# Two-layer mLSTM and stick-breaking attention stack with product-key expert layers

A Trainium2 kernel in Tile, and a series of changes to it. Each change is traced through the code, then its result is given.

The kernel keeps the residual of 512 tokens by 1024 features in eight SBUF tiles `x[k]` and passes it through an mLSTM block, a stick-breaking attention block and a product-key expert block `peer(l)`. Large matmuls split each operand into a high and a low fp32r part and accumulate three products per k-tile in PSUM. The modulation columns `mod[:, j]` come from `ada`, whose steps wait in `background` and are run a few at a time by `tick` between other work. In `peer`, 384 tokens are served by a dense sweep over 128 rows of experts with gates staged in DRAM, while the first 128 tokens fetch their expert rows by indirect DMA. Tile orders the engines from the recorded reads and writes, with some instructions pinned by `keep_in_program_order` or manual schedules.

## The inputs

The reference program's inputs, by name, type and shape:

~~~text
x: float32 [1, 512, 1024]
c: float32 [1, 1024]
ada_w: float32 [2, 1024, 6144]
ada_b: float32 [2, 6144]
norm_mix_g: float32 [2, 1024]
norm_ffn_g: float32 [2, 1024]
ma_w_in: float32 [1, 1024, 3088]
ma_conv_w: float32 [1, 4, 1024]
ma_b_if: float32 [1, 16]
ma_hnorm_g: float32 [1, 8, 128]
ma_w_out: float32 [1, 1024, 1024]
kv_ada_w: float32 [1024, 2048]
kv_ada_b: float32 [2048]
kv_norm_g: float32 [1024]
kv_w: float32 [1024, 2048]
k_norm_g: float32 [64]
sb_w_q: float32 [1, 1024, 1024]
sb_q_norm_g: float32 [1, 64]
sb_w_out: float32 [1, 1024, 1024]
peer_w_q: float32 [2, 1024, 2048]
peer_sub_keys: float32 [2, 2, 128, 128]
peer_u: float32 [2, 16384, 1024]
peer_v: float32 [2, 16384, 1024]
~~~

## The kernel

This version passes the check below. Parts that the changes do not touch are left out, as marked.

~~~python
from contextlib import ExitStack
import concourse.bass as bass
import concourse.tile as tile
from concourse import mybir
from concourse.masks import make_identity
F32 = mybir.dt.float32
F32R = mybir.dt.float32r
F16 = mybir.dt.float16
I32 = mybir.dt.int32
U32 = mybir.dt.uint32
AF = mybir.ActivationFunctionType
OP = mybir.AluOpType
AX = mybir.AxisListType
PSUM = bass.MemoryType.PSUM
DRAM = bass.MemoryType.DRAM
D = 1024
T = 512
KD = D // 128
EPS = 1e-6
NA = 128
LAYERS = 2
NGT = 1
ND = T - 128 * NGT
T0 = T - ND
NSUB = ND // 32
NGRP = NA // 4
GROW = NSUB * 128 + 32
NPRE = 68
RCHUNK = 2.0
KEEP = (4, 4)
DEPTH = 3
SHARE = (1, 3)
GSTEP = (6, 5, 4, 3, 2)
HLB = 3
CHUNK = 8
ROWS8 = ((0, 0), (0, 8), (1, 0), (2, 0))
NB4 = 13
NCAND = 8 * len(ROWS8) + 4 * NB4
GSCALE = 16384.0
MAGIC = 12582912.0
NEG = -3.0e38
TAP = None
def body(tc, nc, A, ctx):
    V, S, G, PE = nc.vector, nc.scalar, nc.gpsimd, nc.tensor
    const = ctx.enter_context(tc.tile_pool(name="const", bufs=1))
    xp = ctx.enter_context(tc.tile_pool(name="xp", bufs=1))
    wp = ctx.enter_context(tc.tile_pool(name="wp", bufs=3))
    dram = ctx.enter_context(tc.tile_pool(name="dram", bufs=1, space=DRAM))
    psA = ctx.enter_context(tc.tile_pool(name="psA", bufs=2, space=PSUM))
    def pp():
        return psA.tile([128, 512], F32, name="pp")
    cc = const.tile([128, KD], F32, name="cc")
    nc.sync.dma_start(cc, A["c"])
    csil = const.tile([128, KD], F32, name="csil")
    S.activation(csil, cc, AF.Silu)
    adab = const.tile([128, 14, KD], F32, name="adab")
    nc.sync.dma_start(adab[:, 0:12], A["ada_b"])
    nc.sync.dma_start(adab[:, 12:14], A["kv_ada_b"])
    mod = const.tile([128, 14, KD], F32, name="mod")
    gn = const.tile([128, 5, KD], F32, name="gn")
    nc.sync.dma_start(gn, A["gains"])
    geff = const.tile([128, 5, KD], F32, name="geff")
    ones = const.tile([128, 128], F32, name="ones")
    V.memset(ones, 1.0)
    eps = const.tile([128, 1], F32, name="eps")
    V.memset(eps, EPS)
    rt = const.tile([128, 4], F32, name="rt")
    scrap = const.tile([128, 1], F32, name="scrap")
    ident = const.tile([128, 128], F32, name="ident")
    make_identity(nc, ident)
    x = [xp.tile([128, T], F32, name=f"x{k}") for k in range(KD)]
    def hpair(pool):
        return [[pool.tile([128, T], F32R, name=f"h{a}{k}", bufs=1) for k in range(KD)] for a in "hl"]
    background = []
    def tick(n):
        for _ in range(min(n, len(background))):
            load, run = background.pop(0)
            load()
            for ahead, _ in background[:2]:
                ahead()
            run()
    def split(hi, lo, src, eng):
        S.copy(hi, src)
        eng.tensor_tensor(lo, src, hi.bitcast(F32), op=OP.subtract)
    def wload(ap, eng):
        raw = wp.tile([128, 1024], F32, name="wraw")
        nc.sync.dma_start(raw, ap)
        hi = wp.tile([128, 1024], F32R, name="whi", bufs=HLB)
        lo = wp.tile([128, 1024], F32R, name="wlo", bufs=HLB)
        split(hi, lo, raw, eng)
        return hi, lo
    def proj(ps, w, h, t0=0):
        (hi, lo), (hh, hl) = w, h
        n = 0
        for k in range(KD):
            ws = slice(k * 128, (k + 1) * 128)
            for a, b in ((hi, hh), (hi, hl), (lo, hh)):
                PE.matmul(ps, a[:, ws], b[k][:, t0:T], start=n == 0, stop=n == 3 * KD - 1)
                n += 1
    def proj_v(ap, vt, pool, h, ticks=0):
        hh, hl = h
        for half in range(2):
            pv = [pool.tile([128, 512], F32, name=f"pv{t}", bufs=1) for t in range(4)]
            for kk in range(4):
                hi, lo = wload(ap[half, kk], G)
                tick(ticks)
                for k2 in range(2):
                    k = 2 * kk + k2
                    ws = slice(k2 * 512, (k2 + 1) * 512)
                    for t in range(4):
                        ts = slice(t * 128, (t + 1) * 128)
                        for i, (a, b) in enumerate(((hh, hi), (hh, lo), (hl, hi))):
                            PE.matmul(pv[t], a[k][:, ts], b[:, ws], start=k == 0 and i == 0, stop=k == KD - 1 and i == 2)
            for t in range(4):
                S.copy(vt[t][:, half * 512:(half + 1) * 512], pv[t])
    def ada(j, ap, pool, ring=None, flush=False):
        def start():
            acc[j] = pool.tile([128, 1024], F32, name="acc", bufs=2)
        raw = {}
        def load(k):
            if k not in raw:
                raw[k] = ring[k % len(ring)] if ring else pool.tile([128, 1024], F32, name="araw", bufs=3)
                nc.sync.dma_start(raw[k], ap[k])
        def part(k):
            if k == 0:
                first = V.tensor_scalar(acc[j], raw[k], csil[:, 0:1], None, op0=OP.mult)
                if j in (2, 8):
                    tc.keep_in_program_order(first)
            else:
                V.scalar_tensor_tensor(acc[j], raw[k], csil[:, k:k + 1], acc[j], op0=OP.mult, op1=OP.add)
        def end():
            ps = pp()
            for k in range(KD):
                PE.matmul(ps[:, k:k + 1], acc[j][:, k * 128:(k + 1) * 128], ones[:, 0:1], start=True, stop=True)
            V.tensor_tensor(mod[:, j], ps[:, 0:KD], adab[:, j], op=OP.add)
            if j in scale_of:
                gain(scale_of[j], j)
        def step(k):
            def run():
                if k == 0:
                    start()
                part(k)
                if k == KD - 1:
                    ends.append(end)
                if ends and (k == 5 or k == KD - 1 and flush):
                    ends.pop(0)()
            return lambda: load(k), run
        return [step(k) for k in range(KD)]
    acc, sums, ends = {}, {}, []
    scale_of = {1: 0, 4: 1, 7: 2, 10: 3, 13: 4}
    def gain(i, j):
        V.scalar_tensor_tensor(geff[:, i], mod[:, j], 1.0, gn[:, i], op0=OP.add, op1=OP.mult)
    def square(ss, k, pool, eng=None):
        if k == 0 and eng:
            sums[0] = pool.tile([128, T], F32, name="sqs", bufs=1)
            S.activation(sums[0], x[k], AF.Square)
            return
        sq = pool.tile([128, T], F32, name="sq", bufs=2)
        S.activation(sq, x[k], AF.Square)
        if eng and k < KD - 2:
            eng.tensor_tensor(sums[0], sums[0], sq, op=OP.add)
            return
        for a in ([sums[0]] if eng and k == KD - 2 else []) + [sq]:
            for t in range(4):
                PE.matmul(ss[:, t:t + 1], a[:, t * 128:(t + 1) * 128], ones[:, 0:1],
                          start=t == 0 and a is (sums[0] if eng else sq) and k == (KD - 2 if eng else 0),
                          stop=k == KD - 1 and t == 3)
    def sqrt_ahead():
        tc.keep_in_program_order(S.activation(scrap, eps, AF.Sqrt))
    def rstd(ss, pin=False):
        S.activation(rt, ss[:, 0:4], AF.Sqrt, bias=eps, scale=1.0 / D)
        r = V.reciprocal(rt, rt)
        if pin:
            tc.keep_in_program_order(r)
    def across(pool):
        pr = pp()
        for t in range(4):
            PE.matmul(pr[:, t * 128:(t + 1) * 128], rt[:, t:t + 1].to_broadcast([128, 128]), ident, start=True, stop=True)
        rr = pool.tile([128, T], F32, name="rr", bufs=1)
        V.tensor_copy(rr, pr)
        return rr
    def in_order():
        return tc.manual_schedule(engines={nc.vector.engine, nc.scalar.engine, nc.gpsimd.engine})
    def scaled(i, k, xa):
        tc.keep_in_program_order(S.activation(xa[k], x[k], AF.Copy, scale=geff[:, i, k:k + 1]))
    def modulate(h, rr, i, xa, j, pool):
        for k in range(KD):
            u = pool.tile([128, T], F32, name="u", bufs=2)
            if k % 2:
                G.tensor_tensor(u, xa[k], rr, op=OP.mult)
            else:
                V.scalar_tensor_tensor(u, x[k], geff[:, i, k:k + 1], rr, op0=OP.mult, op1=OP.mult)
            sh = mod[:, j, k:k + 1]
            S.activation(h[0][k], u, AF.Identity, bias=sh)
            V.scalar_tensor_tensor(h[1][k], u, sh, h[0][k].bitcast(F32), op0=OP.add, op1=OP.subtract)
    def ada_of(l, j, pool, ring=None, flush=False):
        return ada(l * 6 + j, A["ada_w"][l, j], pool, ring, flush)
    def residual(e, ps, j):
        V.scalar_tensor_tensor(x[e], ps, mod[:, j, e:e + 1], x[e], op0=OP.mult, op1=OP.add)
    def out_proj(ap, j, h, pool, ticks=0):
        with tc.tile_pool(name="ss", bufs=1, space=PSUM) as sp:
            ss = sp.tile([128, 512], F32, name="ss")
            for e in range(KD):
                w = wload(ap[e], G)
                tick(ticks)
                ps = pp()
                proj(ps, w, h)
                residual(e, ps, j)
                square(ss, e, pool, G)
                if e == KD - 3:
                    sqrt_ahead()
            rstd(ss)
    def mlstm():
        with ExitStack() as st:
            keep = st.enter_context(tc.tile_pool(name="ml", bufs=1))
            s1 = st.enter_context(ExitStack())
            hin = s1.enter_context(tc.tile_pool(name="mlh", bufs=1))
            qk = [keep.tile([128, T], F32, name=f"qk{e}") for e in range(8)]
            vt = [keep.tile([128, D], F32, name=f"vt{t}") for t in range(4)]
            hx = hpair(hin)
            ahead = []
            with tc.tile_pool(name="nrm", bufs=1) as nrm:
# ... lines 223 to 249 left out
            for j in range(2, 6):
                background.extend(ada_of(0, j, keep, flush=j == 5))
            for j in range(2):
                background.extend(ada_of(1, j, keep))
            for j in range(2):
                background.extend(ada(12 + j, A["kv_ada_w"][j], keep, flush=j == 1))
            oc = keep.tile([128, 64], F32, name="oc")
            V.memset(oc, 0.0)
            V.memset(oc[:, 32:33], 1.0)
            cw = keep.tile([128, 8, 4], F32, name="cw")
            nc.sync.dma_start(cw, A["conv"])
            hg = keep.tile([128, 8], F32, name="hg")
            nc.sync.dma_start(hg, A["hnorm"])
            bif = keep.tile([8, 2], F32, name="bif")
            nc.sync.dma_start(bif, A["b_if"])
            sel = keep.tile([8, 8, 128], F32, name="sel")
# ... lines 266 to 268 left out
            row = early.enter_context(tc.tile_pool(name="mlrow", bufs=1))
            wk = early.enter_context(tc.tile_pool(name="mlc", bufs=2))
            if True:
                w = ahead.pop(0)
                ps = pp()
                proj(ps, w, hx)
                gi = row.tile([8, T], F32, name="gi")
                gf = row.tile([8, T], F32, name="gf")
# ... lines 277 to 280 left out
                lf = row.tile([8, T], F32, name="lf")
                S.activation(lf, gf, AF.Abs)
                S.activation(lf, lf, AF.Exp, scale=-1.0)
                S.activation(lf, lf, AF.Ln, bias=ones[0:8, 0:1])
                V.scalar_tensor_tensor(lf, gf, 0.0, lf, op0=OP.min, op1=OP.subtract)
                mt = row.tile([8, T], F32, name="mt")
                V.tensor_tensor_scan(mt, lf, gi, 0.0, OP.add, OP.max)
                bb = row.tile([8, T], F32, name="bb")
# ... lines 289 to 291 left out
                em = lf
                S.activation(em, mt, AF.Exp, scale=-1.0)
                rw = keep.tile([8, T], F32, name="rw")
                V.tensor_tensor(rw, bb, mt, op=OP.subtract)
                pairs = [(I, J) for I in range(4) for J in range(I, 4)]
                cb = row.tile([8, 10, 128], F32, name="cb")
                for n, (I, J) in enumerate(pairs):
                    if I == J:
                        s = slice(I * 128, (I + 1) * 128)
                        V.tensor_tensor(cb[:, n], gi[:, s], bb[:, s], op=OP.subtract)
                    else:
                        V.tensor_scalar(cb[:, n], cb[:, n - 1], bb[:, J * 128 - 1:J * 128], None, op0=OP.add)
            for e in range(8):
                w = ahead.pop(0) if ahead else wload(A["w_qk"][e], G)
                tick(2 if e else 0)
                ps = pp()
                proj(ps, w, hx)
                buf = wk.tile([128, T + 3], F32, name="cbuf")
                V.memset(buf[:, 0:3], 0.0)
                S.copy(buf[:, 3:T + 3], ps)
                cv = wk.tile([128, T], F32, name="cv")
                V.tensor_scalar(cv, buf[:, 3:T + 3], cw[:, e, 3:4], None, op0=OP.mult)
                for i in range(3):
                    V.scalar_tensor_tensor(cv, buf[:, i:T + i], cw[:, e, i:i + 1], cv, op0=OP.mult, op1=OP.add)
                S.activation(qk[e], cv, AF.Silu)
            pc = pp()
            for n in range(10):
# ... lines 319 to 321 left out
            cols = keep.tile([128, 14, 8], F32, name="cols")
            V.tensor_copy(cols.rearrange("p a b -> p (a b)"), pc[:, 0:112])
            early.close()
            wk = s1.enter_context(tc.tile_pool(name="mlw", bufs=2))
            with tc.tile_pool(name="mlpv", bufs=1, space=PSUM) as pvp:
                proj_v(A["w_v"], vt, pvp, hx, 2)
            og = [wk.tile([128, T], F32, name=f"og{e}", bufs=1) for e in range(8)]
            num = [keep.tile([128, T], F32, name=f"num{e}") for e in range(8)]
# ... lines 330 to 343 left out
            def gate(n):
                for _ in range(n):
                    next(gates, None)
            with tc.tile_pool(name="mlps", bufs=1, space=PSUM) as pq:
                dn = pq.tile([64, T], F32, name="dn")
                def totals(h, *srcs):
                    for i, src in enumerate(srcs):
                        PE.matmul(dn[32 * i:32 * i + 32], oc[:, 32 - h:64 - h], src, start=h == 0, stop=h == 7)
                def rows_of(h):
                    rb = pq.tile([128, T], F32, name="rb", bufs=2)
                    PE.matmul(rb, sel[:, h], rw, start=True, stop=True)
                    return rb
                def scores_of(h, I):
                    e, r0 = h // 2, 64 * (h % 2)
                    rows = slice(r0, r0 + 64)
                    sp = pq.tile([128, T], F32, name="sp", bufs=2)
                    PE.matmul(sp[:, I * 128:T], qk[4 + e][rows, I * 128:I * 128 + 128], qk[e][rows, I * 128:T],
                              start=True, stop=True)
                    return sp
                def weights_of(h, I, rb, sp):
                    lo, s = I * 128, slice(I * 128, T)
                    Dm = wk.tile([128, T], F32, name="Dm")
                    for J in range(I, 4):
                        js = slice(J * 128, (J + 1) * 128)
                        n = pairs.index((I, J))
                        if I == J:
                            V.tensor_scalar(Dm[:, js], rb[:, js], cols[:, n, h:h + 1], 0.0, op0=OP.add, op1=OP.min)
                            S.activation(Dm[:, js], Dm[:, js], AF.Exp)
                        else:
                            S.activation(Dm[:, js], rb[:, js], AF.Exp, bias=cols[:, n, h:h + 1])
                    G.affine_select(Dm[:, lo:lo + 128], Dm[:, lo:lo + 128], pattern=[[1, 128]], compare_op=OP.is_ge,
                                    fill=0.0, base=0, channel_multiplier=-1)
                    Pm = wk.tile([128, T], F32, name=f"P{min(I, 1)}")
# ... lines 377 to 382 left out
                for h in range(8):
                    pn = pq.tile([128, T], F32, name="pn")
                    sps = [scores_of(h, 0), scores_of(h, 1)]
                    P0 = None
                    for I in range(4):
                        Pm = weights_of(h, I, rb, sps[I])
                        tick(1)
                        gate(GSTEP[I])
                        if I == 0 and late:
                            totals(h - 1, *late)
                        s = slice(I * 128, T)
# ... lines 394 to 396 left out
                        if I == 0:
                            P0 = Pm
                        else:
                            G.tensor_tensor(P0[:, s], P0[:, s], Pm[:, s], op=OP.add)
                    if h < 7:
                        rb = rows_of(h + 1)
                    gate(GSTEP[4])
                    S.copy(num[h], pn)
                    sq = wk.tile([128, T], F32, name="cv")
# ... lines 406 to 411 left out
                rows2 = keep.tile([8, 2, T], F32, name="rows2")
# ... lines 413 to 418 left out
                dm = keep.tile([128, 4, 8], F32, name="dm")
# ... lines 420 to 430 left out
            keep2 = st.enter_context(tc.tile_pool(name="ml2", bufs=1))
            wk = st.enter_context(tc.tile_pool(name="mlw2", bufs=2))
            hout = hpair(keep2)
            with tc.tile_pool(name="mlps2", bufs=2, space=PSUM) as pq:
                for h in range(8):
                    rb = pq.tile([128, T], F32, name="rb")
# ... lines 437 to 439 left out
                    y = wk.tile([128, T], F32, name="cv")
                    V.tensor_tensor(y, num[h], rb, op=OP.mult)
                    split(hout[0][h], hout[1][h], y, (V, G)[h % 2])
            tick(len(background))
            while ends:
                ends.pop(0)()
            out_proj(A["w_out"], 2, hout, wk)
    def stick():
        with ExitStack() as st:
            keep = st.enter_context(tc.tile_pool(name="sb", bufs=1))
            s1 = st.enter_context(ExitStack())
            hin = s1.enter_context(tc.tile_pool(name="sbh", bufs=1))
            wk = s1.enter_context(tc.tile_pool(name="sbw", bufs=2))
            hx = hpair(hin)
            hq = hpair(s1.enter_context(tc.tile_pool(name="sbq", bufs=1)))
            nrm = s1.enter_context(tc.tile_pool(name="sbn", bufs=1))
            kT = [keep.tile([128, T], F32, name=f"kT{e}") for e in range(8)]
            qT = [keep.tile([128, T], F32, name=f"qT{e}") for e in range(8)]
            for j in (2, 4, 3, 5):
                background.extend(ada_of(1, j, wk, flush=j == 5))
            g2 = keep.tile([128, 2], F32, name="g2")
            nc.sync.dma_start(g2, A["qk_gain"])
            V.tensor_scalar(g2[:, 1:2], g2[:, 1:2], 0.125, None, op0=OP.mult)
            oc = keep.tile([128, 2, 32], F32, name="oc2")
# ... lines 464 to 472 left out
            vt = [keep.tile([128, D], F32, name=f"sv{t}") for t in range(4)]
            nq = keep.tile([128, 4, 16], F32, name="nq")
            rq = keep.tile([128, 4, 16], F32, name="rq")
            with tc.tile_pool(name="sbps", bufs=1, space=PSUM) as pq:
                def head_sums(e, src, sqs, ss):
                    sq = wk.tile([128, T], F32, name="sq2", bufs=4)
                    S.activation(sq, src, AF.Square)
                    sqs.append(sq)
                    if e % 4 == 3:
                        for i in range(4):
                            PE.matmul(ss[32 * i:32 * i + 32], oc[:, e // 4], sqs.pop(0), start=e == 3, stop=e == 7)
                def head_rms(ss, dst):
                    rows = wk.tile([128, T], F32, name="sq2", bufs=4)
                    V.tensor_copy(rows, ss)
                    tp = pp()
                    for J in range(4):
                        PE.transpose(tp[:, J * 128:(J + 1) * 128], rows[:, J * 128:(J + 1) * 128], ident)
                    for g in range(2):
                        S.activation(dst[:, :, 8 * g:8 * g + 8].rearrange("p J (j r) -> p J j r", r=2),
                                     tp.rearrange("p (J j r) -> p J j r", J=4, j=4)[:, :, :, 2 * g:2 * g + 2],
                                     AF.Sqrt, bias=eps, scale=1.0 / 64.0)
                ssk = pq.tile([128, T], F32, name="ssk")
                ssq = pq.tile([128, T], F32, name="ssq")
                sqs = []
                for e in range(8):
                    w = wload(A["w_k"][e], G)
                    tick(2 if e else 0)
                    ps = pp()
                    proj(ps, w, hx)
# ... lines 502 to 514 left out
                rk = keep.tile([128, 4, 16], F32, name="rk")
# ... lines 516 to 520 left out
                for e in range(8):
                    ps = pp()
                    rx = wk.tile([128, 4, 2, 64], F32, name="rx", bufs=1)
# ... lines 524 to 531 left out
            wk = st.enter_context(tc.tile_pool(name="sbw2", bufs=2))
            oh, ol = hpair(wk)
            with tc.tile_pool(name="sbps2", bufs=1, space=PSUM) as pq:
                def scores(h):
# ... lines 536 to 538 left out
                    for J in range(4):
                        n = (J + 1) * 128
                        js = slice(J * 128, n)
                        z = pq.tile([128, T], F32, name="z", bufs=3)
                        PE.matmul(z[:, :n], qT[e][rows, js], kT[e][rows, :n], start=True, stop=True)
                        p = wk.tile([128, n], F32, name=f"p{J}")
                        m = wk.tile([128, T], F32, name="m", bufs=3)
# ... lines 546 to 551 left out
                        ex = wk.tile([128, T + 1], F32, name="ex", bufs=3)
# ... lines 553 to 558 left out
                def turn(h, ps, aT):
                    b = h % 2
                    for J in range(4):
                        tp = pq.tile([128, 4, 128], F32, name="tp", bufs=2)
# ... lines 563 to 572 left out
                def mix(e, aT):
                    po = pq.tile([128, T], F32, name="po")
                    for I in range(4):
                        s = slice(I * 128, T)
                        for b in range(2):
                            a = aT[:, I + 1:5, I] if b else aT[:, I, I:4]
                            c = slice(64 * b, 64 * b + 64)
                            PE.matmul(po[c, s], vt[I][:, e * 128 + 64 * b:e * 128 + 64 * b + 64], a,
                                      start=I == 0, stop=I == 3)
                    S.copy(oh[e], po)
                    V.tensor_tensor(ol[e], po, oh[e].bitcast(F32), op=OP.subtract)
                ps = scores(0)
                aT = None
                for h in range(16):
                    nx = scores(h + 1) if h < 15 else None
                    if h % 2 == 0:
                        aT = wk.tile([128, 5, 4, 128], F32, name="aT")
# ... lines 590 to 594 left out
    iota = const.tile([128, 128], F16, name="iota")
    G.iota(iota, pattern=[[1, 128]], base=0, channel_multiplier=0, allow_small_or_imprecise_dtypes=True)
    def bc(a, *dims):
        return a.to_broadcast([128, *dims])
    def top16(m, ix, s):
        V.max(m[:, 0:8], s)
        V.max_index(ix[:, 0:8], m[:, 0:8], s)
        V.match_replace(s, m[:, 0:8], s, NEG)
        V.max(m[:, 8:16], s)
        V.max_index(ix[:, 8:16], m[:, 8:16], s)
    def route(t, tv, ti, sc, gdst, out):
        cd = sc.tile([128, 8, NCAND], F32, name="cd")
# ... lines 607 to 613 left out
        gt = sc.tile([128, 8, 16], F32, name="gt")
        px = sc.tile([128, 8, 16], U32, name="px")
# ... lines 616 to 618 left out
        eg = sc.tile([128, 8, 16], F32, name="eg")
# ... lines 620 to 623 left out
        def small(name, dt=F32):
            return sc.tile([128, 128], dt, name=name)
        def floor(dst, src, step):
            V.tensor_scalar(dst, src, 1.0 / step, -0.5 + 0.5 / step, op0=OP.mult, op1=OP.add)
            V.tensor_scalar(dst, dst, MAGIC, None, op0=OP.add)
            V.tensor_scalar(dst, dst, MAGIC, None, op0=OP.subtract)
# ... lines 630 to 662 left out
        t16 = sc.tile([128, 16, 16], F16, name="t16")
# ... lines 664 to 666 left out
        for n, src in enumerate((ii, jj)):
            pd = sc.tile([128, 128, 2], F16, name="pd")
            V.tensor_copy(pd, bc(src[:, :, None], 128, 2))
            yield 0.2
            eq = sc.tile([128, 128, 16], F16, name="eq", bufs=1)
# ... lines 672 to 686 left out
        sm = sc.tile([128, 8], F32, name="sm")
# ... lines 688 to 694 left out
    def peer(l):
        U, Vw, Ur, Vr = A["u"][l], A["v"][l], A["u_rows"][l], A["v"][l].rearrange("a p d -> (a p) d")
        Gd = dram.tile([NGRP, 128, GROW], F32, name=f"g{l}")
        keep = KEEP[l]
        with ExitStack() as st:
            kp = st.enter_context(tc.tile_pool(name="pk", bufs=1))
            ap = st.enter_context(tc.tile_pool(name="pact", bufs=3))
            htok = kp.tile([128, D], F32, name="htok")
            pidx = kp.tile([128, 128], I32, name="pidx")
            pg = kp.tile([128, 128], F32, name="pg")
            held = [kp.tile([128, 4, ND], F32, name=f"sp{g}") for g in range(keep)]
            spd = {g: dram.tile([128, 4 * ND], F32, name=f"spd{l}_{g}") for g in range(keep, NPRE // 4)}
            h = hpair(kp)
            identr = kp.tile([128, 128], F32R, name="identr")
            V.tensor_copy(identr, ident)
            with tc.tile_pool(name="pnrm", bufs=1) as nrm:
                xa = [nrm.tile([128, T], F32, name=f"xa{k}") for k in range(KD)]
# ... lines 712 to 716 left out
            with ExitStack() as s1:
                lst = s1.enter_context(tc.tile_pool(name="plst", bufs=1))
                tv = [lst.tile([128, 16, 16], F32, name=f"tv{t}") for t in range(4)]
                ti = [lst.tile([128, 16, 16], U32, name=f"ti{t}") for t in range(4)]
                with tc.tile_pool(name="pq", bufs=2) as sc, tc.tile_pool(name="pqs", bufs=1, space=PSUM) as pq:
                    keys = sc.tile([128, 2, 128], F32, name="keys", bufs=1)
                    nc.sync.dma_start(keys, A["keys"][l])
                    for e in range(16):
# ... lines 725 to 727 left out
                        qf = sc.tile([128, T], F32, name="qf")
                        S.copy(qf, ps)
                        sp = pq.tile([128, 4, 128], F32, name="sp", bufs=2)
                        for t in range(4):
                            PE.matmul(sp[:, t], qf[:, t * 128:(t + 1) * 128], keys[:, e % 2], start=True, stop=True)
                        sf = sc.tile([128, 4, 128], F32, name="sf", bufs=4)
# ... lines 734 to 736 left out
                pq = s1.enter_context(tc.tile_pool(name="pps", bufs=1, space=PSUM))
                sc = s1.enter_context(tc.tile_pool(name="psc", bufs=1))
                gp = s1.enter_context(tc.tile_pool(name="pg", bufs=2))
                i4 = bc(iota.rearrange("p (a b) -> p a b", b=2)[:, None], CHUNK, 64, 2)
                def pairs(o):
                    return o.rearrange("p t (a b) -> p t a b", b=2)
                parts, nxt = [], [0]
                def fetch():
                    if nxt[0] == NPRE:
                        return
                    raw = wp.tile([128, 1024], F32, name="wraw")
                    nc.sync.dma_start(raw, U[nxt[0]])
                    hi = wp.tile([128, 1024], F32R, name="whi", bufs=HLB)
                    S.copy(hi, raw)
                    parts.append([raw, hi, None])
                    nxt[0] += 1
                def remainder():
                    for p in parts[:1]:
                        if p[2] is None:
                            p[2] = wp.tile([128, 1024], F32R, name="wlo", bufs=HLB)
                            V.tensor_tensor(p[2], p[0], p[1].bitcast(F32), op=OP.subtract)
                def early_acts():
                    for a in range(NPRE):
                        _, hi, lo = parts.pop(0)
                        fetch()
                        ps = pq.tile([128, ND], F32, name="ua", bufs=3, padded_shape=[128, 512])
                        n = 0
                        for k in range(KD):
                            ws = slice(k * 128, (k + 1) * 128)
                            for p, q in ((hi, h[0]), (hi, h[1]), (lo, h[0])):
# ... lines 767 to 770 left out
                                if n == 3 * KD:
                                    if a // 4 < keep:
                                        S.activation(held[a // 4][:, a % 4], ps, AF.Gelu)
                                    else:
                                        ga = ap.tile([128, ND], F32, name="ga")
# ... lines 776 to 779 left out
                def run(n):
                    for _ in range(n):
                        next(acts, None)
                s1.enter_context(tc.manual_schedule(engines={nc.tensor.engine, nc.vector.engine, nc.scalar.engine}))
                def routed(t):
                    gg = sc.tile([128, 128], F32, name="gg")
                    keys = []
                    yield from route(t, tv[t], ti[t], sc, gg, keys)
                    tp = pq.tile([128, 3, 128], F32, name="tp")
                    for i, s in enumerate((*keys, gg)):
                        PE.transpose(tp[:, i], s, ident)
                    aT, bT = (lst.tile([128, 128, 2], F16, name=n, bufs=2) for n in ("aT", "bT"))
                    g16 = lst.tile([128, 128], F16, name="g16")
                    gs, gh, gl = (lst.tile([128, 128], F32, name=n, bufs=2) for n in ("gs", "gh", "gl"))
                    g2 = lst.tile([128, 128, 2], F16, name="g2", bufs=2)
                    yield 0.5
                    V.tensor_copy(aT, bc(tp[:, 0][:, :, None], 128, 2))
                    V.tensor_copy(bT, bc(tp[:, 1][:, :, None], 128, 2))
                    yield 0.7
                    V.tensor_scalar(gs, tp[:, 2], GSCALE, None, op0=OP.mult)
                    V.tensor_copy(g16, gs)
                    V.tensor_copy(gh, g16)
                    V.tensor_tensor(gl, gs, gh, op=OP.subtract)
                    V.tensor_copy(g2, bc(gl[:, :, None], 128, 2))
                    heads[t] = aT, bT, gh, gl, g2
                    yield 0.7
                def gathered():
                    keys = []
                    yield from route(0, tv[0], ti[0], sc, pg, keys)
                    V.scalar_tensor_tensor(pidx, keys[0], 128.0, keys[1], op0=OP.mult, op1=OP.add)
                    yield 0.2
                def advance(gen, us):
                    while us > 0:
                        d = next(gen, None)
                        if d is None:
                            return False
                        us -= d
                    return True
                heads, ahead = {}, [0]
                fetch()
                fetch()
                remainder()
                run(12)
                for q in range(2):
# ... lines 824 to 827 left out
                    S.copy(htok[:, q * 512:(q + 1) * 512], ps)
                gen = routed(NGT)
                while advance(gen, 3.0):
                    run(24)
                    ahead[0] += 1
                def expand(t, o):
                    aT, bT, gh, gl, g2 = heads[t]
                    def dup(s):
                        return bc(s[:, o:o + CHUNK][:, :, None, :], CHUNK, 64, 2)
                    oB = gp.tile([128, CHUNK, 128], F16, name="oB", bufs=3)
                    oA = gp.tile([128, CHUNK, 128], F16, name="oA", bufs=2)
                    oH = gp.tile([128, CHUNK, 128], F16, name="oH", bufs=2)
                    oL = gp.tile([128, CHUNK, 128], F16, name="oL", bufs=2)
                    V.tensor_tensor(pairs(oA), i4, dup(aT), op=OP.is_equal)
                    V.tensor_tensor(pairs(oB), i4, dup(bT), op=OP.is_equal)
                    for n in range(CHUNK):
                        G.tensor_scalar(oH[:, n], oA[:, n], gh[:, o + n:o + n + 1], 1.0, op0=OP.mult, op1=OP.mult)
                        if n < SHARE[0]:
                            G.tensor_scalar(oL[:, n], oA[:, n], gl[:, o + n:o + n + 1], 1.0, op0=OP.mult, op1=OP.mult)
                    k = SHARE[1]
                    V.tensor_tensor(pairs(oL)[:, k:], pairs(oA)[:, k:], dup(g2)[:, k:], op=OP.mult)
                    return oB, oA, oH, oL, gl, o
                def scale(oB, oA, oH, oL, gl, o):
                    for n in range(*SHARE):
                        S.activation(oL[:, n], oA[:, n], AF.Copy, scale=gl[:, o + n:o + n + 1])
                def place(s, c, stg, oB, oA, oH, oL, gl, o):
                    for j in range(CHUNK // 4):
                        gps = pq.tile([128, 4, 128], F32, name="gps", bufs=2)
                        for i in range(4):
                            n = 4 * j + i
                            PE.matmul(gps[:, i], oB[:, n], oH[:, n], start=True, stop=False)
                            PE.matmul(gps[:, i], oB[:, n], oL[:, n], start=False, stop=True)
                        k = c * CHUNK + 4 * j
                        S.activation(stg[:, :, k:k + 4], gps.rearrange("p t a -> p a t"), AF.Copy, scale=1.0 / GSCALE)
                    if c == 32 // CHUNK - 1:
                        nc.scalar.dma_start(Gd[:, :, s * 128:(s + 1) * 128].rearrange("g p c -> p g c"),
                                            stg.rearrange("p (g a) t -> p g (a t)", a=4))
                late = None
                chunks, sofar, ran = (4 - NGT) * 128 // CHUNK, 0, 0
                rest = 24 * (NPRE - ahead[0]) - 12
                def share():
                    n = rest * sofar // (2 * chunks) - ran
                    run(n)
                    return n
                for t in range(NGT, 4):
                    gen = routed(t + 1) if t < 3 else gathered()
                    for sub in range(4):
                        stg = gp.tile([128, 128, 32], F32, name="stg")
                        for c in range(32 // CHUNK):
                            ones_of = expand(t, sub * 32 + c * CHUNK)
                            advance(gen, RCHUNK)
                            sofar += 1
                            ran += share()
                            if late:
                                place(*late)
                            scale(*ones_of)
                            sofar += 1
                            ran += share()
                            late = ((t - NGT) * 4 + sub, c, stg, *ones_of)
                    advance(gen, 1e9)
                place(*late)
                run(24 * NPRE)
            with ExitStack() as s1:
                yq = s1.enter_context(tc.tile_pool(name="py", bufs=1, space=PSUM))
                vp = s1.enter_context(tc.tile_pool(name="pv", bufs=2))
                nt = ND // 128
                y = [[yq.tile([128, 512], F32, name=f"y{t}_{d}") for d in range(2)] for t in range(nt)]
                pre, post = list(range(NPRE // 4)), list(range(NPRE // 4, NGRP))
                order = []
                for n, g in enumerate(post):
                    order.append(g)
                    while pre and len(pre) > (NPRE // 4) * (1 - (n + 1) / len(post)):
                        order.append(pre.pop(0))
                order += pre
                uw = vp.tile([128, 128], F32, name="uw", bufs=1)
                yt = vp.tile([128, D], F32, name="yt", bufs=1)
                def gather(rows, n):
                    r = vp.tile([128, D], F32, name="rows", bufs=4)
                    tc.keep_in_program_order(G.indirect_dma_start(
                        out=r, out_offset=None, in_=rows,
                        in_offset=bass.IndirectOffsetOnAxis(ap=pidx[:, n:n + 1], axis=0)))
                    return r
                def gather_u(n):
                    r = gather(Ur, n)
                    V.scalar_tensor_tensor(r, r, 1.0, htok, op0=OP.mult, op1=OP.mult, accum_out=uw[:, n:n + 1])
                def gather_w():
                    S.activation(uw, uw, AF.Gelu)
                    V.tensor_tensor(uw, uw, pg, op=OP.mult)
                def gather_v(n):
                    r = gather(Vr, n)
                    if n == 0:
                        V.tensor_scalar(yt, r, uw[:, 0:1], None, op0=OP.mult)
                    else:
                        V.scalar_tensor_tensor(yt, r, uw[:, n:n + 1], yt, op0=OP.mult, op1=OP.add)
                todo = [(gather_u, n) for n in range(128)] + [(gather_w,)] + [(gather_v, n) for n in range(128)]
                total, spread, step = len(todo), NA - NPRE - 1 - DEPTH, 0
                def act(a, ga):
                    hi, lo = wload(U[a], V)
                    ps = pp()
                    n = 0
                    for k in range(KD):
                        ws = slice(k * 128, (k + 1) * 128)
                        for p, q in ((hi, h[0]), (hi, h[1]), (lo, h[0])):
                            PE.matmul(ps[:, :ND], p[:, ws], q[k][:, T0:T], start=n == 0, stop=n == 3 * KD - 1)
                            n += 1
                    S.activation(ga, ps[:, :ND], AF.Gelu)
                flat = [4 * g + i for g in order for i in range(4)]
                gbs, gas = {}, {}
                def gload(g):
                    gbs[g] = vp.tile([128, NSUB, 4, 32], F32, name="gb")
                    nc.sync.dma_start(gbs[g].rearrange("p s a t -> p (s a t)"), Gd[g, :, 0:NSUB * 128])
                    if g < keep:
                        gas[g] = held[g]
                    elif g < NPRE // 4:
                        gas[g] = vp.tile([128, 4, ND], F32, name="ga4")
                        nc.sync.dma_start(gas[g].rearrange("p a n -> p (a n)"), spd[g])
                def weights(a):
                    if a % 4 == 0:
                        gload(a // 4)
                    if a < NPRE:
                        ga = gas[a // 4][:, a % 4]
                    else:
                        ga = ap.tile([128, ND], F32, name="ga")
                        act(a, ga)
                    W = vp.tile([128, ND], F32, name="W", bufs=2)
                    V.tensor_tensor(W.rearrange("p (s t) -> p s t", t=32), ga.rearrange("p (s t) -> p s t", t=32),
                                    gbs[a // 4][:, :, a % 4], op=OP.mult)
                    Wh = vp.tile([128, ND], F32R, name="Wh", bufs=DEPTH + 1)
                    Wl = vp.tile([128, ND], F32R, name="Wl", bufs=DEPTH + 1)
                    split(Wh, Wl, W, V)
                    return Wh, Wl
                ready = [weights(a) for a in flat[:DEPTH]]
                for n, a in enumerate(flat):
                    vh, vl = wload(Vw[a], V)
                    Wh, Wl = ready.pop(0)
                    if n + DEPTH < NA:
                        ready.append(weights(flat[n + DEPTH]))
                        step += flat[n + DEPTH] >= NPRE
                    while todo and len(todo) > total * (1 - step / spread):
                        f, *args = todo.pop(0)
                        f(*args)
                    for t in range(nt):
                        ts = slice(t * 128, (t + 1) * 128)
                        for i, (wa, vb) in enumerate(((Wh, vh), (Wh, vl), (Wl, vh))):
                            for d in range(2):
                                PE.matmul(y[t][d], wa[:, ts], vb[:, d * 512:(d + 1) * 512], start=n == 0 and i == 0,
                                          stop=n == NA - 1 and i == 2)
                for f, *args in todo:
                    f(*args)
                s1.enter_context(in_order())
# ... lines 978 to 980 left out
                for t in range(nt):
                    o = vp.tile([128, D], F32, name="rows", bufs=4)
# ... lines 983 to 986 left out
                for k in range(KD):
# ... lines 988 to 991 left out
                    if l + 1 < LAYERS:
                        sqs.append(vp.tile([128, T], F32, name=f"sq{k}", bufs=1))
# ... lines 994 to 1015 left out
def layout(inputs):
    import numpy as np
    I = {k: np.asarray(v) for k, v in inputs.items()}
    def cc(a):
        return np.ascontiguousarray(a)
    def wt(w):
        return cc(w.reshape(8, 128, w.shape[1] // 128, 128).transpose(2, 1, 0, 3).reshape(-1, 128, 1024))
    def wv(w):
        return cc(w.reshape(4, 2, 128, 2, 512).transpose(3, 0, 2, 1, 4).reshape(2, 4, 128, 1024))
    def col(g):
        return cc(g.reshape(-1, 8, 128).transpose(2, 0, 1))
# ... lines 1027 to 1061 left out
def build(nc, arrays):
    A = {n: nc.dram_tensor("in_" + n, a.shape, mybir.dt.from_np(a.dtype), kind="ExternalInput").ap()
         for n, a in arrays.items()}
    A["out"] = nc.dram_tensor("out_x", (128, 8, 512), F32, kind="ExternalOutput").ap()
    for n in ("u", "u_rows", "v"):
        A[n] = [A[f"{n}{l}"] for l in range(LAYERS)]
    with tile.TileContext(nc, schedule_with_timeline_sim=True) as tc:
        with ExitStack() as ctx:
            body(tc, nc, A, ctx)
def kernel(**inputs):
    import numpy as np
    import concourse.bacc as bacc
    from concourse.bass_utils import run_bass_kernel_spmd as run
    arrays = layout(inputs)
    nc = bacc.Bacc("TRN2", target_bir_lowering=False, num_devices=1)
    build(nc, arrays)
    r = run(nc, [{"in_" + n: a for n, a in arrays.items()}], core_ids=[0])
    o = r.results[0]["out_x"]
    return np.ascontiguousarray(o.transpose(1, 0, 2).reshape(1024, 512).T)[None]
~~~

## The check

Each version is built for the chip and then run in the instruction-level simulator with its race detector on. The run must end, and the outputs must be finite and agree with the reference within bounds. A version can fail by a data race (a PSUM bank conflict among them), a semaphore race, a deadlock, NaN or inf, wrong values, a read of memory that it has not written, or a refusal by the build. The simulator fills memory that was never written with NaN and refuses most reads of bytes that still belong to an earlier tile. Tile gives a tile its slot at its first write; tiles of one tag take their slots in the order in which the code first writes them, while other ready work may be reordered; a deadlock over slots is found when the kernel is built.

## Change 1, to the kernel above

~~~diff
--- before.py
+++ after.py
@@ -76,8 +76,8 @@
         for _ in range(min(n, len(background))):
             load, run = background.pop(0)
             load()
-            for ahead, _ in background[:2]:
-                ahead()
+            if background:
+                background[0][0]()
             run()
     def split(hi, lo, src, eng):
         S.copy(hi, src)
@@ -119,7 +119,7 @@
         raw = {}
         def load(k):
             if k not in raw:
-                raw[k] = ring[k % len(ring)] if ring else pool.tile([128, 1024], F32, name="araw", bufs=3)
+                raw[k] = ring[k % len(ring)] if ring else pool.tile([128, 1024], F32, name="araw", bufs=2)
                 nc.sync.dma_start(raw[k], ap[k])
         def part(k):
             if k == 0:
~~~

The change makes `tick` load only the next queued step ahead of the current one, instead of the next two, and reduces the `araw` tag from three buffers to two. Two things are to be checked: whether each `araw` slot's last reader in `part` is issued before the load that reuses that slot, and whether callers stepping `ada` outside `tick` keep at most two `araw` tiles live.

In `tick`, call the popped step m. Its `load()` does nothing when the preceding pass has already put the tile in `raw`. `background[0][0]()` then starts the load of step m+1, and `run()` traces `part` for step m. With two `araw` slots, step m+1 takes the slot of step m-1. That tile's reader is the `tensor_scalar` or `scalar_tensor_tensor` traced by the preceding `run()`, which needs its own load, `csil` and `acc[j]`, and nothing of step m+1. Tile makes the DMA wait for that read, so two tiles are live and no wait closes a circle. `if background:` guards the last step.

The printed callers extend `background` with 4 + 2 + 2 columns of 8 steps from `keep` in `mlstm` and four columns from `wk` in `stick`. They give no `ring`, and `tick` holds them to that count of two. Where a `ring` is given, `ring[k % len(ring)]` replaces the `araw` tile. Of the raw tiles `part(k)` reads `raw[k]` alone, so a load followed directly by its run occupies one slot, and a load traced further ahead would wait on a read that needs nothing after it.

Verdict: it passes the check.

Result: the version passed the check.

## Change 2, to the kernel above

~~~diff
--- before.py
+++ after.py
@@ -920,7 +920,7 @@
                     else:
                         V.scalar_tensor_tensor(yt, r, uw[:, n:n + 1], yt, op0=OP.mult, op1=OP.add)
                 todo = [(gather_u, n) for n in range(128)] + [(gather_w,)] + [(gather_v, n) for n in range(128)]
-                total, spread, step = len(todo), NA - NPRE - 1 - DEPTH, 0
+                total, spread, step = len(todo), NA - NPRE - 5 - DEPTH, 0
                 def act(a, ga):
                     hi, lo = wload(U[a], V)
                     ps = pp()
@@ -932,7 +932,7 @@
                             n += 1
                     S.activation(ga, ps[:, :ND], AF.Gelu)
                 flat = [4 * g + i for g in order for i in range(4)]
-                gbs, gas = {}, {}
+                gbs, gas, two = {}, {}, []
                 def gload(g):
                     gbs[g] = vp.tile([128, NSUB, 4, 32], F32, name="gb")
                     nc.sync.dma_start(gbs[g].rearrange("p s a t -> p (s a t)"), Gd[g, :, 0:NSUB * 128])
~~~

The change lowers `spread` by four, so the `todo` gathers are paced over fewer column steps, and adds an empty list `two`. Two things are to be checked: whether the `while todo` loop stays bounded and in list order for every value of `step` against `spread`, and whether each of the four `rows` slots is released by its reader without waiting on a later gather.

`spread` is now 128 - 68 - 5 - 3 = 52 and `total` is 128 + 1 + 128 = 257. `order` begins with group 17, so `flat[:DEPTH]` is columns 68, 69 and 70, and `step` counts the other 57 of the 60 columns from 68 up. At `step` 1 the bound is about 252.06 and five entries leave the list. At `step` 52 the bound is 0 and the list is emptied. From 53 to 57 the bound is negative, but `while todo and` tests the empty list first. `todo.pop(0)` always takes the front, so the loop is bounded and list order holds.

Each `gather` makes one `rows` tile, written by the indirect DMA and read by the VectorE instruction of the same `gather_u` or `gather_v` call. The fifth tile waits for the reader of the first. That reader needs `htok`, or `uw` and `yt`, all produced by entries earlier in the list or before the loop. No reader waits on a later gather, so every slot is freed. `two` is read by nothing printed.

Verdict: it passes the check.

Result: the version passed the check.

## Change 3, to the kernel above

~~~diff
--- before.py
+++ after.py
@@ -310,7 +310,7 @@
                 V.memset(buf[:, 0:3], 0.0)
                 S.copy(buf[:, 3:T + 3], ps)
                 cv = wk.tile([128, T], F32, name="cv")
-                V.tensor_scalar(cv, buf[:, 3:T + 3], cw[:, e, 3:4], None, op0=OP.mult)
+                S.activation(cv, ps, AF.Copy, scale=cw[:, e, 3:4])
                 for i in range(3):
                     V.scalar_tensor_tensor(cv, buf[:, i:T + i], cw[:, e, i:i + 1], cv, op0=OP.mult, op1=OP.add)
                 S.activation(qk[e], cv, AF.Silu)
@@ -440,6 +440,7 @@
                     y = wk.tile([128, T], F32, name="cv")
                     V.tensor_tensor(y, num[h], rb, op=OP.mult)
                     split(hout[0][h], hout[1][h], y, (V, G)[h % 2])
+            out_proj(A["w_out"], 2, hout, wk, 2)
             tick(len(background))
             while ends:
                 ends.pop(0)()
~~~

The change computes the first convolution tap into `cv` with a ScalarE copy scaled from `ps`, and adds an `out_proj` call with `ticks` of 2 before the final `tick(len(background))`. Two things are to be checked: whether `cv` holds the same product that the `buf` read gave before the remaining taps accumulate, and whether each `x[e]` receives the `w_out` residual exactly once.

`S.copy(buf[:, 3:T + 3], ps)` places `ps` unchanged in the columns that the first tap used to read. The new line reads `ps` itself with `scale=cw[:, e, 3:4]`. The Trainium skill's page "ScalarE: Activation LUTs" gives an ACTIVATE as func(scale * in + bias), so a Copy yields the same product per partition. Tile holds the slot of `ps` until both ScalarE reads are done, and the remaining three taps still read `buf`. `cv` is right.

`out_proj` runs `e` over 8 tiles and calls `residual(e, ps, j)` on each, which writes `x[e]` as `ps` times `mod[:, j, e:e + 1]` plus `x[e]`. The added call passes `A["w_out"]`, 2 and `hout`. After `while ends`, the existing call passes the same three. That is 16 updates for 8 tiles: if r is the projected and gated mLSTM output, every `x[e]` leaves as x + 2r instead of x + r.

The second call's `square` and `rstd` measure x + 2r, so `rt` fits it, and the layers after it work from a wrong residual.

Verdict: it gives wrong values.

Result: the version gave wrong values.

~~~text
output 0 (1, 512, 1024): relative error 7.508e-01 (under 2e-2 is asked for); farthest at (0, 347, 137): 38.781707763671875 for 15.332152366638184
~~~

## Change 4, on top of change 1

~~~diff
--- before.py
+++ after.py
@@ -920,7 +920,7 @@
                     else:
                         V.scalar_tensor_tensor(yt, r, uw[:, n:n + 1], yt, op0=OP.mult, op1=OP.add)
                 todo = [(gather_u, n) for n in range(128)] + [(gather_w,)] + [(gather_v, n) for n in range(128)]
-                total, spread, step = len(todo), NA - NPRE - 1 - DEPTH, 0
+                total, spread, step = len(todo), NA - NPRE - 5 - DEPTH, 0
                 def act(a, ga):
                     hi, lo = wload(U[a], V)
                     ps = pp()
@@ -932,7 +932,7 @@
                             n += 1
                     S.activation(ga, ps[:, :ND], AF.Gelu)
                 flat = [4 * g + i for g in order for i in range(4)]
-                gbs, gas = {}, {}
+                gbs, gas, two = {}, {}, []
                 def gload(g):
                     gbs[g] = vp.tile([128, NSUB, 4, 32], F32, name="gb")
                     nc.sync.dma_start(gbs[g].rearrange("p s a t -> p (s a t)"), Gd[g, :, 0:NSUB * 128])
~~~

The change lowers `spread` by four, so that the `todo` entries are issued over fewer columns, and adds an unused list `two` beside `gbs` and `gas`. Two things are to be checked: whether all 128 columns of `uw` are accumulated before `gather_w` reads them, and whether the `while todo` loop ends correctly once `step` exceeds `spread`.

`todo` lists `gather_u` for n = 0 to 127, then `gather_w`, then 128 `gather_v`, and the loop takes entries by `todo.pop(0)`. With `spread` = 128 - 68 - 5 - 3 = 52, the bound at `step` 26 is 257 * 0.5 = 128.5. The list is cut to 128 entries there, so the 129 entries gone are the 128 `gather_u` and then `gather_w`. Each `gather_u` writes its own column through `accum_out=uw[:, n:n + 1]`. The `S.activation(uw, uw, AF.Gelu)` reads the whole tile after all 128 writes in code order, and Tile makes ScalarE wait for them. No column is missing.

`flat` starts with columns 68, 69 and 70, which `ready` takes before the loop, so `step` counts 60 - 3 = 57 columns. At 52 the factor `1 - step / spread` is exactly 0 and the list empties. At 53 the bound is about -4.9, but `while todo and` stops on the empty list before comparing. The closing `for f, *args in todo` then has nothing to run, and `two` is read by nothing printed.

Verdict: it passes the check.

Result: the version passed the check.

## Change 5, on top of change 1

~~~diff
--- before.py
+++ after.py
@@ -443,7 +443,6 @@
             tick(len(background))
             while ends:
                 ends.pop(0)()
-            out_proj(A["w_out"], 2, hout, wk)
     def stick():
         with ExitStack() as st:
             keep = st.enter_context(tc.tile_pool(name="sb", bufs=1))
@@ -827,7 +826,7 @@
                             PE.matmul(ps[:, k * 128:(k + 1) * 128], h[n][4 * q + k][:, 0:128], identr, start=n == 0, stop=n == 1)
                     S.copy(htok[:, q * 512:(q + 1) * 512], ps)
                 gen = routed(NGT)
-                while advance(gen, 3.0):
+                while advance(gen, 2.4):
                     run(24)
                     ahead[0] += 1
                 def expand(t, o):
~~~

The change removes the `out_proj` call at the end of `mlstm` and lowers the per-round budget of `advance` before the expansion loop from 3.0 to 2.4. Two things are to be checked: whether `x` and `rt` hold the mLSTM residual and its statistics when their next readers run, and whether `heads[NGT]` is complete and `rest` stays consistent with the activations already run.

`hout` is allocated in `keep2`, a pool entered on `st`. The loop over eight heads fills it by `split(hout[0][h], hout[1][h], y, (V, G)[h % 2])`. The removed line was the last statement of that block and handed `hout` to `proj`. What now follows is `tick(len(background))` and the `ends` loop, which work on modulation columns, and then `st` closes and frees `hout`, which no projection has read.

`out_proj` also held `residual(e, ps, j)`, which adds the product with `A["w_out"]`, scaled by `mod[:, 2]`, to each of the eight `x[e]`, and `rstd(ss)`, which refills `rt` from the updated tiles. Neither runs here. `x` leaves `mlstm` without the mLSTM branch, and `rt` is not refreshed by statistics of the updated residual.

The second place holds. `while advance(gen, 2.4)` repeats until `routed(NGT)` ends, so `heads[NGT]` is filled. With `run(24)` per round, 12 + 24 * `ahead[0]` + `rest` is 24 * 68 = 1632 for any number of rounds. The lost branch alone makes the output wrong, since every block after `mlstm` starts from a residual without the mLSTM branch.

Verdict: it gives wrong values.

Result: the version gave wrong values.

~~~text
output 0 (1, 512, 1024): relative error 1.171e+00 (under 2e-2 is asked for); farthest at (0, 287, 578): 19.761096954345703 for -19.43241310119629
~~~
